# A change to a kernel

A Trainium2 kernel in raw Bass. Each change is traced through the code before it is run; then its result is given, and at the end why.

## The inputs

From the reference program:

~~~python
D_MODEL = 1024
BATCH = 1
SEQ = 512
DEPTH = 1
CHUNK = 64
N_MEM = 256
EPS = 1e-6
ROPE_THETA = 10000.0
NEG = -1e30
A_HEADS = 4
A_DK = 64
A_DV = 2 * A_DK
A_QK_W = A_HEADS * 2 * A_DK
A_WIDTH = A_HEADS * A_DV
Q_BLOCK = 128
B_HEADS = 8
B_DH = 64
B_WIDTH = B_HEADS * B_DH
B_LEFT_CHUNKS = 8
B_MAX_REL = 256
X_HEADS = 4
X_DH = D_MODEL // X_HEADS
D_FF = -(-(8 * D_MODEL) // (3 * 256)) * 256
OFF_QA = 0
OFF_KA = OFF_QA + A_QK_W
OFF_VA = OFF_KA + A_QK_W
OFF_QB = OFF_VA + A_WIDTH
OFF_KB = OFF_QB + B_WIDTH
OFF_VB = OFF_KB + B_WIDTH
OFF_GA = OFF_VB + B_WIDTH
OFF_GB = OFF_GA + D_MODEL
IN_COLS = OFF_GB + D_MODEL
GRID_W = 64
CTX_LEN = 256
D_HYENA = 512
D_GLA = D_MODEL - D_HYENA
GLA_HEADS = 4
GLA_DK = D_GLA // 2
GLA_DV = D_GLA
GLA_HEAD_DK = GLA_DK // GLA_HEADS
GLA_HEAD_DV = GLA_DV // GLA_HEADS
GATE_RANK = 16
GATE_NORMALIZER = 16.0
GLA_CHUNK = 64
SHORT_CONV = 3
FILTER_EMB = 33
FILTER_BANDS = (FILTER_EMB - 1) // 2
FILTER_HIDDEN = 64
FAST_DECAY_PCT = 0.3
def setup_inputs(seed=0):
    out = dict(first_inputs(seed))
    for name, value in second_inputs(seed + 1).items():
        if name != "x":
            out[name + "_2"] = value
    return out
def setup_inputs(seed=0):
    import zlib
    import numpy as np
    out = dict(_drawn_inputs(seed))
    spreads = {}
    factors = {'lam_k1': 3.595,
     'lam_q2': 3.807,
     'rel_bias': 8.0,
     'norm_cross_g': 8.0,
     'norm_mem_g': 6.595,
     'ctx_2': 3.68,
     'c_ctx_2': 4.791,
     'conv_b_2': 3.777,
     'gk_b_fwd_2': 8.0,
     'gk_w_bwd_2': 3.787,
     'gk_b_bwd_2': 8.0,
     'gla_norm_2': 8.0,
     'norm_ffn_g': 5.65,
     'norm_mlp_2': 3.799}
    for name, (base, spread) in spreads.items():
        noise = np.random.default_rng([zlib.crc32(name.encode()), seed]).standard_normal(out[name].shape)
        drawn = base * np.exp(spread * noise) if base else spread * noise
        out[name] = __import__('jax').numpy.asarray(drawn.astype(out[name].dtype))
    for name, factor in factors.items():
        out[name] = (out[name] * factor).astype(out[name].dtype)
    return out
~~~

## The kernel

This version passes the check below. Parts that the changes do not touch are left out, as marked.

~~~python
import collections
from contextlib import ExitStack
import concourse.bass as bass
import numpy as np
from concourse import mybir
ALU = mybir.AluOpType
ACT = mybir.ActivationFunctionType
AX = mybir.AxisListType
F32 = mybir.dt.float32
F32R = mybir.dt.float32r
P = 128
D = 1024
DT = D // P
S = 512
# ... lines 15 to 21 left out
B_HEADS, B_DH = 8, 64
X_HEADS = 4
D_FF = 2816
FT = D_FF // P
# ... lines 26 to 32 left out
RANK = 16
# ... lines 34 to 41 left out
HYP_FIRST = (4, 8, 5, 9, 6, 10, 7, 11, 0, 1)
HYP_LAST = (2, 3)
WEAVE = ([("hyp", i) for i in HYP_FIRST] + [("uu", 0), ("uu", 4), ("hyp", 2), ("uu", 1), ("uu", 5), ("hyp", 3)]
# ... lines 45 to 50 stand in the diff
            ("subln_g", 1), ("gla_norm_2", 1), ("hyena_bias_2", 4), ("gk_b_fwd_2", 2),
            ("gk_b_bwd_2", 2), ("c_2", 8), ("c_ctx_2", 8), ("b_ada_2", 48), ("conv_w_2", 36),
            ("conv_b_2", 12)]
VEC_AT, _at = {}, 0
for _name, _n in VEC_ROWS:
    VEC_AT[_name] = _at
# ... lines 57 to 59 left out
class Stage:
    def __init__(self, name, n, kt, source, ring=(0, 1, 2)):
        self.name, self.n, self.kt, self.source, self.ring = name, n, kt, source, ring
class Unit:
    def __init__(self, stage, i, u):
        self.stage, self.i, self.u = stage, i, u
        self.slot, self.turn = u % SLOTS, u // SLOTS
        self.out = self.bank = self.free = None
class Own:
    def __init__(self, eng, sem):
        self.eng, self.sem, self.n = eng, sem, 0
    def mark(self, ins):
        ins.then_inc(self.sem, 1)
        self.n += 1
    def settle(self):
        self.eng.wait_ge(self.sem, self.n)
    def step(self, ins):
        self.mark(ins)
        self.settle()
def build(nc, t, out):
    ctx = ExitStack()
    with ctx:
        top = [16896]
        def place(name, shape, dt=F32, at=None):
            size = int(np.prod(shape[1:])) * 4
            if at is None:
                at = top[0]
                top[0] += (size + 31) // 32 * 32
            assert at + size <= 229344, (name, at + size)
            return nc.alloc_sbuf_tensor_at(name, shape, dt, offset=at)
        def sem(name):
            return ctx.enter_context(nc.semaphore(name))
        raw = [place(f"raw{i}", [P, SLAB_KT, P]) for i in range(SLOTS)]
        WH = [place(f"WH{i}", [P, SLAB_KT, P], F32R) for i in range(SLOTS)]
        WL = [place(f"WL{i}", [P, SLAB_KT, P], F32R) for i in range(SLOTS)]
# ... lines 95 to 100 left out
        r = place("r", [P, S])
        acc = place("acc", [P, S])
        tmp = [place(f"tmp{i}", [P, S]) for i in range(4)]
        ident = place("ident", [P, P])
        ones = place("ones", [P, P])
        swap = place("swap", [P, P])
# ... lines 107 to 113 stand in the diff
        tiny = place("tiny", [P, 16])
        warm = place("warm", [P, 1])
        tok_r = place("tok_r", [P, 12])
        head_r4 = place("head_r4", [P, G_HEADS, ST])
        nrm = place("nrm", [P, HT])
        gate_w = place("gate_w", [2 * RANK, 2, 256])
        Z = (top[0] + 511) // 512 * 512
        def z(name, kb, shape, dt=F32):
            return place(name, shape, dt, at=Z + int(kb * 1024))
        def hz(name, kb, shape, dt=F32):
            return place(name, shape, dt, at=h_at + int(kb * 1024))
# ... lines 125 to 130 left out
        gates = z("gates", 48, [P, 2 * DT, S])
        tok = z("tok", 48, [P, ST, D])
        rope = z("rope", 64, [P, 2, S])
# ... lines 134 to 141 stand in the diff
        pA = [z(f"pA{i}", 64 + 4 * i, [P, 2, S]) for i in range(4)]
        attB = [z(f"attB{i}", kb, [P, ST, S]) for i, kb in enumerate((8, 32))]
        pB = [z(f"pB{i}", 96 + 2 * i, [P, S]) for i in range(4)]
# ... lines 145 to 160 left out
        oH = z("oH", 0, [P, DT, S], F32R)
        oL = z("oL", 16, [P, DT, S], F32R)
# ... lines 163 to 226 left out
        yH = hz("yH", 0, [P, DT, S], F32R)
        yL = hz("yL", 16, [P, DT, S], F32R)
        mH = [z(f"mH{i}", 32 * i, [P, DT, S], F32R) for i in range(2)]
        mL = [z(f"mL{i}", 32 * i + 16, [P, DT, S], F32R) for i in range(2)]
        final = z("final", 64, [P, ST, D])
# ... lines 232 to 238 stand in the diff
            v = w.rearrange("(k p) n -> p k n", p=P)[:, k0:k0 + kt, :]
            return lambda i: v[:, :, (i + c0) * P:(i + c0 + 1) * P]
# ... lines 241 to 243 left out
        w_ada = t["w_ada_2"][0].rearrange("(k p) n -> p k n", p=P)
        w_ckv = t["w_ckv"][0]
        gu = t["w_gate_up"][0].rearrange("(k p) n -> p k n", p=P)
# ... lines 247 to 251 left out
        stages = [
# ... lines 253 to 255 left out
            Stage("qkb", 8, DT, columns(w_in, c0=12), (0, 1)),
            Stage("gate", 16, DT, columns(w_in, c0=24), (0, 1)),
            Stage("up", 16, 4, pairs(up_a, up_b)),
            Stage("out", 8, DT, columns(t["w_out"][0])),
            Stage("mk", 8, DT, columns(w_ckv)),
            Stage("mv", 8, DT, columns(w_ckv, c0=8)),
# ... lines 262 to 268 stand in the diff
            Stage("sa", 5, 4, columns(t["k_dft"], kt=4)),
            Stage("sb", 4, 4, columns(t["k_dft"], kt=4, c0=4)),
            Stage("qp", 2, DT, columns(w_in2, c0=12)),
            Stage("ogp", 4, DT, columns(w_in2, c0=20)),
            Stage("grp", 1, DT, lambda i: gates_slab),
            Stage("kp", 2, DT, columns(w_in2, c0=14)),
# ... lines 275 to 279 left out
        ] + [Stage(f"m1_{q}", 8, DT, columns(w_m1, c0=8 * q)) for q in (0, 1)] + [
            Stage("m2_0", 8, DT, columns(w_m2, 0)),
            Stage("m1_2", 8, DT, columns(w_m1, c0=16)),
            Stage("m2_1", 8, DT, columns(w_m2, 8)),
            Stage("m1_3", 8, DT, columns(w_m1, c0=24)),
            Stage("m2_2", 8, DT, columns(w_m2, 16)),
            Stage("m2_3", 8, DT, columns(w_m2, 24)),
        ]
# ... lines 288 to 315 stand in the diff
            return at[name, 0].out
        width = lambda s_: 2 * RANK if s_.name == "grp" else P
        slab_in = [sem(f"slab_in{i}") for i in range(SLOTS)]
        high_done = sem("high_done")
        low_done = sem("low_done")
        unit_done = sem("unit_done")
        bank_free = sem("bank_free")
        res = {n: sem("res_" + n) for n in
               ("up", "out", "co", "gu", "dn2", "wo", "m1", "m2_3")}
        tok_in, const_in, vec_in, tables_in, rel_in = (
            sem(n) for n in ("tok_in", "const_in", "vec_in", "tables_in", "rel_in"))
        vec_t, vec_ok, x_t, x_sq, x_c, x_acc, stat_sum, stat_v, stat_r = (
            sem(n) for n in ("vec_t", "vec_ok", "x_t", "x_sq", "x_c", "x_acc", "stat_sum",
                             "stat_v", "stat_r"))
        row_kept = sem("row_kept")
        silu_c, rel_ok, rel_out, rel_back, rel_mm, bias_ok = (
# ... lines 332 to 343 stand in the diff
            sem(n) for n in ("y_ok", "silu_done", "mem_in", "own_v", "own_a", "mod_ok"))
        ctx_in, gla_in, filt_in = (sem(n) for n in ("ctx_in", "gla_in", "filt_in"))
        og_h, yc_ok, yc_h = (sem(n) for n in ("og_h", "yc_ok", "yc_h"))
        h_ok, y_high, head_n = sem("h_ok"), sem("y_high"), sem("head_n")
        mix_high, mem_high, sum_ok, mg_high, o_high, prod_ok, f_high, m_high = (
            sem(n) for n in ("mix_high", "mem_high", "sum_ok", "mg_high", "o_high", "prod_ok", "f_high", "m_high"))
        res_high = {n: sem("high_" + n) for n in ("out", "co")}
        res_sq = {n: sem("square_" + n) for n in ("out", "co", "dn2", "wo", "m2_3")}
        md_t, md_h, md_ok = (sem(n) for n in ("md_t", "md_h", "md_ok"))
        g_mm, g_y, g_ln, g_cum, g_ex, g_arg, g_qk, g_done = (
            sem("gla_" + n) for n in ("mm", "y", "ln", "cum", "ex", "arg", "qk", "done"))
        kend_mm, kend_kept, state_mm, state_ok, fb_mm, att_ok, o_mm, o_sq = (
            sem(n) for n in ("kend_mm", "kend_kept", "state_mm", "state_ok", "fb_mm", "att_ok", "o_mm", "o_sq"))
        gh_v, gh_r, gh_scaled, gh_turned, gh_y = (sem("gla_head_" + n) for n in ("v", "r", "scaled", "turned", "y"))
        f_mm, f_arg, f_sin, f_out = (sem("filt_" + n) for n in ("mm", "arg", "sin", "out"))
        ab_done, ab_sq, ab_h, ab_l, nsum_ok, nrm_mm, nrm_v, nrm_r = (
            sem(n) for n in ("ab_done", "ab_sq", "ab_h", "ab_l", "nsum_ok", "nrm_mm", "nrm_v", "nrm_r"))
        x_ok, x_moved, conv_t, tok_rr, rr_mm = (sem(n) for n in ("x_ok", "x_moved", "conv_t", "tok_rr", "rr_mm"))
        w_ok, wt_mm, wt_h, wt_l, y_t, y_h, y_l, yt_mm, y2_ok = (
            sem(n) for n in ("w_ok", "wt_mm", "wt_h", "wt_l", "y_t", "y_h", "y_l", "yt_mm", "y2_ok"))
        fin_h, fin_t, fin_c, fin_out = (sem(n) for n in ("fin_h", "fin_t", "fin_c", "fin_out"))
# ... lines 365 to 372 stand in the diff
        A_ITEMS, B_ITEMS, C_ITEMS = A_HEADS * ST, B_HEADS * ST, X_HEADS * ST
        AB = A_ITEMS + B_ITEMS
        HEAD_STEPS = (22, 26, 30, 34)
        STEPS = AB + 4
        def item(g):
# ... lines 378 to 383 stand in the diff
            k = with_half.index(g)
            return fill_units[k // 2], k % 2
        def cross_half(s_):
            return (at["cq", 3 + s_ // 2], s_ % 2) if s_ < 10 else (None, 0)
        FILL = [(at[name, i], p) for name, i in WEAVE for p in ((0, 1) if name == "hyp" else (None,))]
# ... lines 389 to 391 left out
        def ended_at(s_):
            un, part = FILL[s_ - 1] if 0 < s_ <= len(FILL) else (None, 0)
# ... lines 394 to 397 left out
        def _(sp):
            sp.dma_start(ident[:], t["k_square"][0]).then_inc(tok_in, 16)
            sp.dma_start(tok[:], t["x"][0].rearrange("(t p) d -> p t d", p=P)).then_inc(tok_in, 16)
            for k, dst in enumerate((swap, anti)):
                sp.dma_start(dst[:], t["k_square"][1 + k]).then_inc(const_in, 16)
            sp.dma_start(rel_ext[:, 0:REL], t["rel_bias"][0]).then_inc(rel_in, 16)
            for name, n in VEC_ROWS:
                c = VEC_AT[name]
# ... lines 406 to 408 left out
                    src = src.rearrange("a b -> (a b)") if len(src.shape) == 2 else src.rearrange("a b c -> (a b c)")
                sp.dma_start(vecload[c:c + n, side, :], src.rearrange("(n p) -> n p", p=P)).then_inc(vec_in, 16)
# ... lines 411 to 423 stand in the diff
                sp.dma_start(gate_w[d * RANK:(d + 1) * RANK, d, :], t[name][0]).then_inc(gla_in, 16)
            load(first_u("gate"), at["up", 3].u)
            sp.wait_ge(unit_done, first_u("up"))
            sp.dma_start(memtok[:], t["mem"][0].rearrange("(t p) d -> p t d", p=P)).then_inc(mem_in, 16)
            load(at["up", 3].u, at["cq", 3].u)
            sp.wait_ge(bank_free, first_out("cq"))
            sp.dma_start(ctxtok[:], t["ctx_2"][0].rearrange("(t p) d -> p t d", p=P)).then_inc(ctx_in, 16)
            load(at["cq", 3].u, first_u("kp"))
            sp.wait_ge(md_ok, 2 * DT)
            sp.dma_start(masks[:], t["k_square"][3:5].rearrange("k p c -> p k c")).then_inc(gla_in, 16)
            sp.dma_start(reset[:], t["k_reset"]).then_inc(gla_in, 16)
            load(first_u("kp"), len(U_))
            for tt in (2, 0, 3, 1):
                if tt < 2:
                    sp.wait_ge(fin_dve, tt + 1)
                else:
                    sp.wait_ge(fin_act, tt - 1)
                sp.dma_start(out[0][tt * P:(tt + 1) * P, :], final[:, tt, :]).then_inc(fin_out, 16)
            sp.wait_ge(fin_out, 64)
        @block.gpsimd
        def _(pool):
# ... lines 445 to 450 left out
            for un in U_:
                s_, n = un.stage, width(un.stage)
                pool.wait_ge(high_done, un.u + 1)
                pool.tensor_tensor(WL[un.slot][:, 0:s_.kt, 0:n], raw[un.slot][:, 0:s_.kt, 0:n],
                                   WH[un.slot][:, 0:s_.kt, 0:n].bitcast(F32),
                                   ALU.subtract).then_inc(low_done, 1)
        @block.scalar
        def _(act):
            own = Own(act, own_a)
            act.wait_ge(const_in, CONSTS_IN)
            def high(u):
                if u >= len(U_):
                    return
                un = U_[u]
                act.wait_ge(slab_in[un.slot], un.turn * 16 + 16)
                if u >= SLOTS:
                    act.wait_ge(unit_done, u - SLOTS + 1)
                s_, n = un.stage, width(un.stage)
                act.activation(WH[un.slot][:, 0:s_.kt, 0:n], raw[un.slot][:, 0:s_.kt, 0:n],
                               ACT.Copy).then_inc(high_done, 1)
# ... lines 471 to 532 left out
            def exp_ab(g):
                kind, n = item(g)
# ... lines 535 to 547 left out
            def keep_ab(m):
                kind, n = item(m)
# ... lines 550 to 555 left out
                dst = (attA if kind == "a" else attB)[h % 2]
# ... lines 557 to 559 left out
            for g in range(STEPS):
                if g < AB:
                    exp_ab(g)
                un, part = half_at(g)
# ... lines 564 to 604 left out
            def exp_c(n):
                act.wait_ge(maxed["c"], n + 1)
                if n >= 4:
                    act.wait_ge(turned["c"], n - 3)
                k = 2 * (n % 4)
                act.activation(pC[n % 4][:], bank(3 + n % 3, MEM), ACT.Exp, bias=tiny[:, k:k + 1], scale=1.0 / 16,
                               accum_out=tiny[:, 8 + k:9 + k]).then_inc(exped["c"], 1)
            def keep_c(m):
                h, qt = m // ST, m % ST
                act.wait_ge(turned["c"], m + 1)
                if h >= 2:
                    act.wait_ge(pv_done["c"], h - 1)
                act.activation(pcT[h % 2][:, :, qt * P:(qt + 1) * P],
                               bank(7, MEM).rearrange("p (t c) -> p t c", c=P), ACT.Copy).then_inc(kept["c"], 1)
            def high_c(h):
                act.wait_ge(pv_done["c"], h + 1)
# ... lines 621 to 625 left out
            for s_ in range(C_ITEMS + 2):
                if s_ < C_ITEMS:
                    exp_c(s_)
                un, part = cross_half(s_)
# ... lines 630 to 635 left out
            high_c(X_HEADS - 1)
            def context(un):
                squared(un, g="norm_ffn_g")
                prep_tile(MEM, 16, un.i, ctxT[:, un.i, :], ctx_sq)
# ... lines 640 to 654 stand in the diff
                if i % 2 == 0:
                    act.wait_ge(bank_free, un.out + 1)
                    act.activation(tmp[i // 2 % 3][:], tmp[i // 2 % 3][:], ACT.Silu).then_inc(silu_done, 1)
# ... lines 658 to 665 stand in the diff
                    act.dma_start(zT[:], t["k_z"]).then_inc(filt_in, 16)
                    act.dma_start(fw[0:EMB, 0, :], t["filt_w1_2"][0]).then_inc(filt_in, 16)
                    act.dma_start(fw[:, 1, :], t["filt_w2_2"][0]).then_inc(filt_in, 16)
                    act.dma_start(fw[:, 2, :], t["filt_w3_2"][0]).then_inc(filt_in, 16)
                    for k, name in enumerate(("filt_b1_2", "filt_b2_2", "filt_b3_2", "filt_freq_2")):
                        act.dma_start(fvec[:, k:k + 1], t[name].rearrange("a p -> p a")).then_inc(filt_in, 16)
# ... lines 672 to 687 stand in the diff
                    act.wait_ge(ab_done, tt + 1)
                    for j in range(2):
                        ins = act.activation(abH[:, j, tt, :], ab[j][:], ACT.Copy)
# ... lines 691 to 702 left out
            def keep_spec(un, dst, m=P):
                high(un.u + SLOTS)
                act.activation(dst, bank(un.bank, S, m), ACT.Copy).then_inc(bank_free, 1)
# ... lines 706 to 756 left out
            def conv_middle(un):
# ... lines 758 to 763 left out
                dst = x0c[:, tile, :] if tile < 4 else wk[:, tile - 4, :] if tile < 8 else tmp[2 + tile % 2][:]
# ... lines 765 to 855 left out
        def _(pe):
# ... lines 857 to 878 left out
            def unit(un, rh, rl, n=S, m=P, extra=None):
# ... lines 880 to 882 left out
                for dst, rh_, rl_, n_ in [(bank(un.bank, n, m), rh, rl, n)] + ([extra(un)] if extra else []):
                    k, kt = 0, un.stage.kt
# ... lines 885 to 913 left out
            def opening(name, rh, rl, order, ready, group):
                first = [at[name, j] for j in range(group)]
# ... lines 916 to 980 left out
            def score_ab(g):
                kind, n = item(g)
# ... lines 983 to 985 left out
                if kind == "a":
                    if n >= 2:
                        pe.wait_ge(exped["ab"], g - 1)
                    for c in range(2):
                        rows = slice(64 * c, 64 * c + 64)
                        ins = pe.matmul(ps[:, 3 + 2 * (n % 2) + c, 0:nk], qA[rows, h, q], kA[rows, h, 0:nk],
                                        start=True, stop=True)
                else:
# ... lines 994 to 997 left out
                    rows = slice(64 * (h % 2), 64 * (h % 2) + 64)
# ... lines 999 to 1001 left out
            def turn_ab(m):
                kind, n = item(m)
# ... lines 1004 to 1010 left out
            def weigh_ab(head):
                pe.wait_ge(kept["ab"], ST * (head + 1))
                if head < A_HEADS:
# ... lines 1014 to 1016 left out
                    v, c, rows, src = vA, slice(h * P, (h + 1) * P), slice(0, P), attA[h % 2]
                else:
# ... lines 1019 to 1023 left out
                    v, c, rows, src = vB, slice(h * B_DH, (h + 1) * B_DH), slice(64 * (h % 2), 64 * (h % 2) + 64), attB[h % 2]
# ... lines 1025 to 1031 left out
            for g in range(STEPS):
# ... lines 1033 to 1046 left out
                un, part = half_at(g)
# ... lines 1048 to 1073 left out
            def score_c(n):
                h, q = n // ST, slice(n % ST * P, (n % ST + 1) * P)
                if n >= 3:
                    pe.wait_ge(exped["c"], n - 2)
# ... lines 1078 to 1082 left out
                ins.then_inc(scored["c"], 1)
            def turn_c(m):
                pe.wait_ge(normed["c"], m + 1)
                if m:
                    pe.wait_ge(kept["c"], m)
                for b in range(2):
                    ins = pe.transpose(ps[:, 7, b * P:(b + 1) * P], pC[m % 4][:, b * P:(b + 1) * P], ident[:])
                ins.then_inc(turned["c"], 1)
# ... lines 1091 to 1097 stand in the diff
                        ins = pe.matmul(bank(b_), vc[:, b, c], pcT[h % 2][:, b, :], start=(b == 0), stop=(b == 1))
                ins.then_inc(pv_done["c"], 1)
            for i in range(3):
# ... lines 1101 to 1104 left out
            for s_ in range(C_ITEMS + 4):
                if s_ < C_ITEMS:
                    score_c(s_)
                un, part = cross_half(s_)
                if un:
# ... lines 1110 to 1122 stand in the diff
                m = s_ - 2
                if m >= ST and m % ST == 1:
# ... lines 1125 to 1133 stand in the diff
                if i < 2:
                    piece(un, oH, oL, (6, 7), 6, DT)
                else:
                    unit(un, oH, oL)
# ... lines 1138 to 1154 stand in the diff
                    pe.matmul(bank(6, S, HID), fw[0:EMB, 0, :], zT[:], start=True, stop=True).then_inc(f_mm, 1)
                else:
                    pe.wait_ge(f_sin, i)
                    pe.matmul(bank(6, S, HID), fw[:, i, :], fh[(i - 1) % 2][:], start=True, stop=True).then_inc(f_mm, 1)
            def filter_out(tt):
                pe.wait_ge(f_sin, 3)
                if tt >= 2:
                    pe.wait_ge(ab_done, tt - 1)
                for j in range(2):
# ... lines 1164 to 1182 stand in the diff
            for i in range(8):
# ... lines 1184 to 1192 stand in the diff
                unit(at["dn2", i], fH[:, 15:22], fL[:, 15:22])
                if i == 1:
# ... lines 1195 to 1217 left out
            def gate_mm(g):
                if g:
                    pe.wait_ge(g_y, g)
                else:
                    pe.wait_ge(bank_free, at["grp", 0].out + 1)
# ... lines 1223 to 1259 left out
            def states(k):
# ... lines 1261 to 1264 left out
                for half_ in range(2):
                    h = 2 * (g % 2) + half_
                    rows = slice(64 * half_, 64 * half_ + 64)
# ... lines 1268 to 1278 left out
            def scores_gla(h):
                rows = slice(64 * (h % 2), 64 * (h % 2) + 64)
# ... lines 1281 to 1291 left out
            def weigh_gla(h):
                rows = slice(64 * (h % 2), 64 * (h % 2) + 64)
# ... lines 1294 to 1375 left out
            for tt in range(ST):
                ins = pe.matmul(ps[:, 7, tt:tt + 1], acc[:, tt * P:(tt + 1) * P], ones[:, 0:1], start=True, stop=True,
                                skip_group_check=True)
            ins.then_inc(stat_sum, 1)
        @block.vector
        def _(dve):
# ... lines 1382 to 1393 left out
            def rest(src, dh, dl):
                return dve.tensor_tensor(dl, src, dh.bitcast(F32), ALU.subtract)
# ... lines 1396 to 1419 left out
            for c in range(2):
                own.step(dve.tensor_tensor(lam_parts[:, 2 * c, :], lam_parts[:, 2 * c, :], lam_parts[:, 2 * c + 1, :], ALU.mult))
                dve.reduce_sum(lam_s[:, c:c + 1], lam_parts[:, 2 * c, :], AX.X).then_inc(lam_ok, 1)
            dve.wait_ge(lam_exp, 1)
# ... lines 1424 to 1428 left out
            for i in range(9):
                if i < 8:
                    un = at["rope", i]
                    dve.wait_ge(unit_done, un.u + 1)
# ... lines 1433 to 1441 left out
            def times_r(dst, rr=r, n=S):
                def one(un):
                    dve.wait_ge(unit_done, un.u + 1)
                    dve.tensor_tensor(dst(un.i), bank(un.bank, n), rr[:, 0:n], ALU.mult).then_inc(bank_free, 1)
                return one
            def values(name, c0, rr=r, n=S):
                for i in range(st[name].n):
                    un = at[name, i]
                    dve.wait_ge(unit_done, un.u + 1)
                    if i >= 2:
# ... lines 1452 to 1460 stand in the diff
            gate_tile = times_r(lambda i: gates[:, i, :])
            def evict_ab(g):
                un, part = half_at(g)
                if part:
                    if un.stage.name == "qkb":
                        qk_tile(un)
                        return
                    if un.i == 0:
                        dve.wait_ge(pv_done["ab"], 3)
                    if un.i == 4:
                        dve.wait_ge(pv_done["ab"], 4)
                    gate_tile(un)
            def max_ab(g):
                kind, n = item(g)
                h, qt = n // ST, n % ST
                nk, k = (qt + 1) * P, 2 * (n % 4)
                dve.wait_ge(scored["ab"], g + 1)
                if kind == "a":
# ... lines 1479 to 1481 left out
                    dve.tensor_scalar(tiny[:, k:k + 2], tiny[:, k:k + 2], -(A_DK ** -0.5), None, ALU.mult).then_inc(maxed["ab"], 1)
                else:
                    if n >= 4:
                        dve.wait_ge(turned["ab"], g - 3)
# ... lines 1486 to 1489 left out
                    dve.tensor_scalar(tiny[:, k:k + 1], tiny[:, k:k + 1], -1.0, None, ALU.mult).then_inc(maxed["ab"], 1)
            def norm_ab(g):
                kind, n = item(g)
                nk, k = (n % ST + 1) * P, 2 * (n % 4)
                dve.wait_ge(exped["ab"], g + 1)
# ... lines 1495 to 1611 left out
            def max_c(n):
                k = 2 * (n % 4)
                dve.wait_ge(scored["c"], n + 1)
                own.step(dve.tensor_reduce(tiny[:, k:k + 1], bank(3 + n % 3, MEM), AX.X, ALU.max))
                dve.tensor_scalar(tiny[:, k:k + 1], tiny[:, k:k + 1], -1.0 / 16, None, ALU.mult).then_inc(maxed["c"], 1)
            def norm_c(n):
                k, p = 2 * (n % 4), pC[n % 4][:]
                dve.wait_ge(exped["c"], n + 1)
                own.step(dve.reciprocal(tiny[:, 8 + k:9 + k], tiny[:, 8 + k:9 + k]))
                dve.tensor_scalar(p, p, tiny[:, 8 + k:9 + k], None, ALU.mult).then_inc(normed["c"], 1)
            def out_c(h):
                dve.wait_ge(pv_done["c"], h + 1)
# ... lines 1624 to 1631 stand in the diff
                    max_c(s_)
                un, part = cross_half(s_ - 1) if s_ else (None, 0)
                if part:
# ... lines 1635 to 1646 left out
            for p in range(FT):
                gate_un, up_un = at["gu", 2 * p], at["gu", 2 * p + 1]
                dve.wait_ge(unit_done, gate_un.u + 1)
                dve.tensor_tensor(tmp[p % 3][:], bank(gate_un.bank), r[:], ALU.mult).then_inc(bank_free, 1)
                dve.wait_ge(unit_done, up_un.u + 1)
# ... lines 1652 to 1656 left out
                rest(tmp[3][:], fH[:, p, :], fL[:, p, :]).then_inc(res["gu"], 1)
                dve.wait_ge(res["gu"], p + 1)
# ... lines 1659 to 1671 left out
            def filter_rows(un_i):
                tt = un_i // 2
                if un_i % 2 == 0:
# ... lines 1675 to 1682 left out
                    dve.tensor_tensor(ab[1][:], hb[0][:], hb[1][:], ALU.subtract).then_inc(ab_done, 1)
# ... lines 1684 to 1694 left out
            residual("dn0", squares=False, after=filter_layer)
            own.step(dve.memset(nsum[:], 0.0))
# ... lines 1697 to 1707 stand in the diff
                own.mark(dve.scalar_tensor_tensor(gain[:, c, :], mod[:, m:m + DT, col], 1.0,
                                                  vec[:, VEC_AT[name]:VEC_AT[name] + DT], ALU.add, ALU.mult))
            own.settle()
            c = VEC_AT["norm_final_g"]
            own.step(dve.tensor_tensor(gain[:, 3, :], gain[:, 0, :], vec[:, c:c + DT], ALU.mult))
# ... lines 1713 to 1727 left out
            def modulate(n0, src, rr, n, which, shift, dh, dl):
                for k in range(DT + 1):
# ... lines 1730 to 1734 left out
                    if k >= 1:
                        q = k - 1
                        dve.wait_ge(md_h, n0 + k)
                        dve.scalar_tensor_tensor(dl[:, q, :], tmp[q % 3][:, 0:n], shift(q), dh[:, q, :].bitcast(F32),
                                                 ALU.add, ALU.subtract).then_inc(md_ok, 1)
                dve.wait_ge(md_ok, n0 + DT)
            modulate(0, x, bank(6), S, 3, lambda k: mod[:, k, 0:1], hH, hL)
            def copy_unit(name, i, dst, scale=1.0, also=None, m=P):
                un = at[name, i]
                dve.wait_ge(unit_done, un.u + 1)
# ... lines 1745 to 1826 left out
            def conv(un):
                tile, b3 = un.i, bank(un.bank).rearrange("p (r c) -> p r c", c=CHUNK)
                dst = x0c[:, tile, :] if tile < 4 else wk[:, tile - 4, :] if tile < 8 else tmp[2 + tile % 2][:]
# ... lines 1830 to 2026 left out
def kernel(**inputs):
# ... lines 2028 to 2039 left out
    outs = []
    for i, (shape, dtype) in enumerate(_OUTS):
        dt = _mybir.dt.from_np(_np.dtype(dtype))
        outs.append(nc.dram_tensor(f"out_{i}_dram", shape, dt, kind="ExternalOutput").ap())
# ... lines 2044 to 2047 left out
~~~

## The check

Each version is built for the chip and then run in the instruction-level simulator with its race detector on. The run must end, and the outputs must be finite and agree with the reference within bounds. A version can fail by a data race, a semaphore race, a deadlock, NaN or inf, wrong values, a read of memory that it has not written, or a refusal by the build. The simulator fills memory that was never written with NaN and refuses most reads of bytes that still belong to an earlier tile. The race detector takes semaphore waits and drains, with what follows from them, as order. Queue order serves between TensorE's matmuls and transposes, except in the row-tile case below; on another engine it does not order a compute instruction's write after an earlier compute instruction's read, whatever the distance. It also counts as data races, when nothing orders them, two engines on one PSUM bank and 32-partition quadrant, reads included; two matmuls from different row tiles of one tiling mode into one bank and quadrant; and two Pool instructions in which different Q7 cores both read or both write the same 16 partitions, the cores being counted from each operand's start partition. A wait on an engine's compute instruction covers its earlier compute instructions. Most reads of SBUF or PSUM bytes last written under another tensor's name are refused, padding included.

## Change 1, to the kernel above

~~~diff
--- before.py
+++ after.py
@@ -45,6 +45,7 @@
          + [("uu", i) for i in (2, 6, 3, 7)])
 STATE_ORDER = (0, 2, 1, 3)
 SLOTS = 3
+ADA_PARTS = 12
 SLAB_KT = 8
 VEC_ROWS = [("norm_mix_g", 8), ("norm_cross_g", 8), ("norm_mem_g", 8), ("norm_ffn_g", 8),
             ("norm_final_g", 8), ("norm_mix_2", 8), ("norm_mlp_2", 8), ("norm_final_2", 8),
@@ -107,7 +108,6 @@
         anti = place("anti", [P, P])
         vec = place("vec", [P, VECS])
         cS = place("cS", [P, DT, 2])
-        cR = place("cR", [P, DT, 4], F32R)
         mod = place("mod", [P, 48, 2])
         gain = place("gain", [P, 4, DT])
         lam_s = place("lam_s", [P, 8])
@@ -134,8 +134,9 @@
         vecload = z("vecload", 68, [P, 2, P])
         lam_parts = z("lam_parts", 70, [P, 4, A_DK])
         bias_t = z("bias_t", 80, [P, B_HEADS, S])
-        rows = [z(f"rows{i}", kb, [4, S]) for i, kb in enumerate((93, 89))]
-        mod_rows = hz("mod_rows", 0, [48, 4, P])
+        rows = [z(f"rows{i}", kb, [P, 256]) for i, kb in enumerate((93, 89))]
+        mod_rows = hz("mod_rows", 0, [64, 4, P])
+        ada_w = [z(f"ada_w{i}", kb, [P, DT, S]) for i, kb in enumerate((28, 72))]
         hankel = z("hankel", 0, [P, B_HEADS, S])
         rel_ext = z("rel_ext", 16, [B_HEADS, 768])
         attA = [z(f"attA{i}", 48 + 8 * i, [P, ST, S]) for i in range(2)]
@@ -232,7 +233,7 @@
         ps = ctx.enter_context(nc.psum_tensor("ps", [P, 8, S], F32))
         def bank(i, n=S, m=P):
             return ps[0:m, i, 0:n]
-        mod_dram = nc.dram_tensor("mod_rows_dram", (4, 6 * D), F32, kind="Internal")
+        mod_dram = nc.dram_tensor("mod_rows_dram", (P, 3 * D), F32, kind="Internal")
         x_dram = nc.dram_tensor("x_kept_dram", (P, DT, S), F32, kind="Internal")
         bias_dram = nc.dram_tensor("bias_ext", (B_HEADS, 768), F32, kind="Internal")
         def columns(w, k0=0, kt=DT, c0=0):
@@ -262,7 +263,6 @@
             Stage("cq", 8, DT, columns(t["w_cq"][0]), (0, 1)),
             Stage("co", 8, DT, columns(t["w_co"][0])),
             Stage("gu", 44, DT, pairs(gu[:, :, 0:D_FF], gu[:, :, D_FF:2 * D_FF])),
-            Stage("ada", 48, DT, lambda i: w_ada[:, 2 * (i % 4):2 * (i % 4) + 2, i // 4 * S:(i // 4 + 1) * S]),
             Stage("dn0", 8, 8, columns(t["w_down"][0], 0, 8)),
             Stage("dn1", 8, 7, columns(t["w_down"][0], 8, 7)),
             Stage("dn2", 8, 7, columns(t["w_down"][0], 15, 7)),
@@ -288,28 +288,21 @@
         st = {s_.name: s_ for s_ in stages}
         order = []
         for s_ in stages:
-            if s_.name in ("gu", "dn0"):
-                first = 0 if s_.name == "gu" else st["gu"].n
-                for i in range(s_.n):
-                    order.append((s_, i))
-                    if first + i < st["ada"].n:
-                        order.append((st["ada"], first + i))
-            elif s_.name == "hyp":
+            if s_.name == "hyp":
                 order += [(st[name], i) for name, i in WEAVE]
             elif s_.name == "ogp":
                 order += [(s_, 0), (s_, 1), (st["grp"], 0), (s_, 2), (s_, 3)]
-            elif s_.name not in ("ada", "uu", "grp"):
+            elif s_.name not in ("uu", "grp"):
                 order += [(s_, i) for i in range(s_.n)]
         U_ = [Unit(s_, i, u) for u, (s_, i) in enumerate(order)]
         at = {(un.stage.name, un.i): un for un in U_}
         outs, in_bank, made = 0, {}, collections.Counter()
         for un in U_:
-            if un.stage.name != "ada":
-                un.out, un.bank = outs, un.stage.ring[made[un.stage.name] % len(un.stage.ring)]
-                made[un.stage.name] += 1
-                un.free = in_bank.get(un.bank, 0)
-                outs += 1
-                in_bank[un.bank] = outs
+            un.out, un.bank = outs, un.stage.ring[made[un.stage.name] % len(un.stage.ring)]
+            made[un.stage.name] += 1
+            un.free = in_bank.get(un.bank, 0)
+            outs += 1
+            in_bank[un.bank] = outs
         def first_u(name):
             return at[name, 0].u
         def first_out(name):
@@ -332,12 +325,14 @@
             sem(n) for n in ("silu_c", "rel_ok", "rel_out", "rel_back", "rel_mm", "bias_ok"))
         rot_done, roped, v_turned, v_kept, sig_done = (
             sem(n) for n in ("rot_done", "roped", "v_turned", "v_kept", "sig_done"))
-        cond_ok, mod_in, mod_mm, lam_exp, lam_ok = (
-            sem(n) for n in ("cond_ok", "mod_in", "mod_mm", "lam_exp", "lam_ok"))
+        ada_done, mod_in, mod_mm, lam_exp, lam_ok = (
+            sem(n) for n in ("ada_done", "mod_in", "mod_mm", "lam_exp", "lam_ok"))
+        ada_in = sem("ada_in")
         row_out = [sem(f"row_out{i}") for i in range(2)]
-        scored, maxed, exped, normed, turned, kept, pv_done, pv_out = (
+        scored, maxed, exped, normed, turned, kept, pv_done = (
             {k: sem(f"{n}_{k}") for k in ("ab", "c")} for n in
-            ("scored", "maxed", "exped", "normed", "turned", "kept", "pv_done", "pv_out"))
+            ("scored", "maxed", "exped", "normed", "turned", "kept", "pv_done"))
+        pv_out = sem("pv_out")
         out_a, out_b = sem("out_a"), sem("out_b")
         head_sq, head_mm, head_v, head_r = (sem(n) for n in ("head_sq", "head_mm", "head_v", "head_r"))
         y_ok, silu_done, mem_in, own_v, own_a, mod_ok = (
@@ -365,8 +360,6 @@
         fin_dve, fin_act = sem("fin_scaled_dve"), sem("fin_scaled_act")
         STATS = ["x", "mem", "cross", "ctx", "ffn", "fin1", "mix2", "mlp2", "fin2"]
         stat_no = {n: i for i, n in enumerate(STATS)}
-        def wide(a):
-            return a[:].rearrange("p (a b) c -> p a (b c)", a=2)
         def vcol(name, i=0):
             c = VEC_AT[name]
             return vec[:, c + i:c + i + 1]
@@ -378,6 +371,8 @@
             return ("a", g) if g < A_ITEMS else ("b", g - A_ITEMS)
         fill_units = [at["qkb", i] for i in range(8)] + [at["gate", i] for i in range(16)]
         with_half = [g for g in range(STEPS) if g not in HEAD_STEPS]
+        def ada_after(i):
+            return i % 2 == 1 and 0 <= (i - 3) // 2 < ADA_PARTS
         def half_at(g):
             if g not in with_half:
                 return None, 0
@@ -411,13 +406,24 @@
             sp.dma_start(rope[:], t["k_rope"].rearrange("a p s -> p a s")).then_inc(tables_in, 16)
             for k, name in enumerate(("lam_q1", "lam_k1", "lam_q2", "lam_k2")):
                 sp.dma_start(lam_parts[:, k, :], t[name][0].partition_broadcast(P)).then_inc(tables_in, 16)
+            def load_ada(b, part):
+                if part == 0:
+                    if b < 2:
+                        sp.wait_ge(unit_done, first_u("gu"))
+                    else:
+                        sp.wait_ge(ada_done, b - 1)
+                    if b:
+                        sp.wait_ge(ada_in, 64 * b)
+                for k in (4 * part, 4 * part + 2):
+                    sp.dma_start(ada_w[b % 2][:, k:k + 2, :], w_ada[:, k:k + 2, b * S:(b + 1) * S]).then_inc(ada_in, 16)
             def load(lo, hi):
                 for un in U_[lo:hi]:
                     if un.u >= SLOTS:
                         sp.wait_ge(low_done, un.u - (SLOTS - 1))
                     s_ = un.stage
-                    dst = wide(raw[un.slot]) if s_.name == "ada" else raw[un.slot][:, 0:s_.kt, 0:width(s_)]
-                    sp.dma_start(dst, s_.source(un.i)).then_inc(slab_in[un.slot], 16)
+                    sp.dma_start(raw[un.slot][:, 0:s_.kt, 0:width(s_)], s_.source(un.i)).then_inc(slab_in[un.slot], 16)
+                    if s_.name == "gu" and 0 <= un.i - SLOTS < 2 * ADA_PARTS:
+                        load_ada((un.i - SLOTS) // 2, (un.i - SLOTS) % 2)
             load(0, first_u("gate"))
             sp.wait_ge(const_in, CONSTS_IN)
             for d, name in enumerate(("gk_w_fwd_2", "gk_w_bwd_2")):
@@ -640,15 +646,13 @@
             follow("co", context)
             stat("ctx", rc, MEM)
             stat("ffn", r)
-            def keep_rows(i):
-                if i % 4 == 3:
-                    b = i // 4
-                    if b >= 2:
-                        act.wait_ge(row_out[b % 2], 16 * (b // 2))
-                    act.wait_ge(unit_done, at["ada", i].u + 1)
-                    act.activation(rows[b % 2][:], bank(5, S, 4), ACT.Copy).then_inc(row_kept, 1)
-                    act.wait_ge(row_kept, b + 1)
-                    act.dma_start(mod_dram[:, b * S:(b + 1) * S], rows[b % 2][:]).then_inc(row_out[b % 2], 16)
+            def keep_rows(b):
+                if b >= 2:
+                    act.wait_ge(row_out[b % 2], 16 * (b // 2))
+                act.wait_ge(ada_done, b + 1)
+                act.activation(rows[b % 2][:], bank(5, 256), ACT.Copy).then_inc(row_kept, 1)
+                act.wait_ge(row_kept, b + 1)
+                act.dma_start(mod_dram[:, b * 256:(b + 1) * 256], rows[b % 2][:]).then_inc(row_out[b % 2], 16)
             for i in range(2 * FT):
                 un = at["gu", i]
                 high(un.u + SLOTS)
@@ -658,8 +662,8 @@
                 else:
                     act.wait_ge(prod_ok, i // 2 + 1)
                     act.activation(fH[:, i // 2, :], tmp[3][:], ACT.Copy).then_inc(f_high, 1)
-                high(at["ada", i].u + SLOTS)
-                keep_rows(i)
+                if ada_after(i - 1):
+                    keep_rows((i - 4) // 2)
             for i in range(8):
                 high(at["dn0", i].u + SLOTS)
                 if i == 0:
@@ -672,16 +676,17 @@
                     act.dma_start(fout[:], t["filt_wout_2"][0]).then_inc(filt_in, 16)
                 if i == 3:
                     act.dma_start(decay[:], t["k_decay"].rearrange("(t p) c -> p t c", p=P)).then_inc(filt_in, 16)
-                if i < 4:
-                    high(at["ada", 2 * FT + i].u + SLOTS)
-                    keep_rows(2 * FT + i)
                 if i in (2, 4, 6):
                     act.wait_ge(f_arg, i // 2)
                     act.activation(fh[(i // 2 - 1) % 2][:], ft[0][:], ACT.Sin).then_inc(f_sin, 1)
                 if i == 4:
                     for k in range(2):
                         act.wait_ge(row_out[k], 16 * 6)
-                    act.dma_start(mod_rows[:], mod_dram[:, :].rearrange("c (m p) -> m c p", p=P)).then_inc(mod_in, 16)
+                    for q in range(2):
+                        for e in range(2):
+                            first = 32 * (2 * q + e)
+                            act.dma_start(mod_rows[32 * e:32 * e + 24, 2 * q:2 * q + 2, :],
+                                          mod_dram[first:first + 2, :].rearrange("c (m p) -> m c p", p=P)).then_inc(mod_in, 16)
             def high_ab(un):
                 if un.i % 2:
                     tt = un.i // 2
@@ -1091,7 +1096,7 @@
             def weigh_c(h):
                 pe.wait_ge(kept["c"], ST * (h + 1))
                 if h:
-                    pe.wait_ge(pv_out["c"], 2 * h)
+                    pe.wait_ge(pv_out, 2 * h)
                 for j, b_ in enumerate((2, 6)):
                     c = slice((2 * h + j) * P, (2 * h + j + 1) * P)
                     for b in range(2):
@@ -1110,13 +1115,13 @@
                     half(un, part, hH, hL)
                 if s_ == 10:
                     begin(co0)
-                    pe.wait_ge(pv_out["c"], 2)
+                    pe.wait_ge(pv_out, 2)
                     piece(co0, oH, oL, (0, 1), 0, DT)
                 if s_ == 11:
                     begin(co1)
                     piece(co1, oH, oL, (0, 1), 0, DT)
                 if s_ in (14, 16):
-                    pe.wait_ge(pv_out["c"], 4)
+                    pe.wait_ge(pv_out, 4)
                     piece(co0 if s_ == 14 else co1, oH, oL, (2, 3), 2, DT)
                 if 0 <= s_ - 2 < C_ITEMS:
                     turn_c(s_ - 2)
@@ -1125,9 +1130,9 @@
                     weigh_c(m // ST - 1)
                 if s_ == 18:
                     for un in (co0, co1):
-                        pe.wait_ge(pv_out["c"], 6)
+                        pe.wait_ge(pv_out, 6)
                         piece(un, oH, oL, (4, 5), 4, DT)
-            pe.wait_ge(pv_out["c"], 2 * X_HEADS)
+            pe.wait_ge(pv_out, 2 * X_HEADS)
             pe.wait_ge(ctx_in, 16)
             for i in range(DT):
                 un = at["co", i]
@@ -1138,17 +1143,17 @@
                 prep_tile(ctxtok, 2, 16, i)
             pe.wait_ge(x_acc, 3 * DT)
             pe.matmul(bank(6, MEM), ones[:], ctx_acc[:], start=True, stop=True).then_inc(stat_sum, 1)
-            def ada(i):
-                un = at["ada", i]
-                pe.wait_ge(low_done, un.u + 1)
-                if i % 4 == 0 and i:
-                    pe.wait_ge(row_kept, i // 4)
-                for q in range(2):
-                    for w in (WH, WL):
-                        k = 2 * (i % 4) + q
-                        ins = pe.matmul(bank(5, S, 4), cR[:, k, :], wide(w[un.slot])[:, q, :],
-                                        start=(k == 0 and w is WH), stop=(k == DT - 1 and w is WL))
-                ins.then_inc(unit_done, 1)
+            def ada(b):
+                pe.wait_ge(ada_in, 64 * (b + 1))
+                if b:
+                    pe.wait_ge(row_kept, b)
+                for k in range(0, DT, 2):
+                    for q in range(2):
+                        for e in range(2):
+                            j = 32 * (2 * q + e)
+                            ins = pe.matmul(ps[j:j + 2, 5, 0:256], cS[:, k + q, :], ada_w[b % 2][:, k + q, e * 256:(e + 1) * 256],
+                                            start=(k == 0), stop=(k == DT - 2), skip_group_check=True)
+                ins.then_inc(ada_done, 1)
             def filter_mm(i):
                 if i == 0:
                     pe.wait_ge(filt_in, 16 * 9)
@@ -1164,19 +1169,18 @@
                     ins = pe.matmul(bank((3, 6)[tt % 2] + j), fh[0][:, tt * P:(tt + 1) * P],
                                     fout[:, j * D_HY:(j + 1) * D_HY], start=True, stop=True)
                 ins.then_inc(f_out, 1)
-            pe.wait_ge(cond_ok, 1)
+            pe.wait_ge(silu_c, 2)
             for i in range(2 * FT):
                 if i == 0:
                     opening("gu", hH, hL, tiles(), res["co"], 1)
                     stat("ffn", res["co"], DT)
                 else:
                     unit(at["gu", i], hH, hL)
-                ada(i)
+                if ada_after(i):
+                    ada((i - 3) // 2)
             pe.wait_ge(res["gu"], 15)
             for i in range(8):
                 unit(at["dn0", i], fH[:, 0:8], fL[:, 0:8])
-                if i < 4:
-                    ada(2 * FT + i)
                 if i in (1, 3, 5):
                     filter_mm(i // 2)
             filter_out(0)
@@ -1184,9 +1188,13 @@
                 unit(at["dn1", i], fH[:, 8:15], fL[:, 8:15])
                 if i in (1, 3, 5):
                     filter_out(i // 2 + 1)
-            pe.wait_ge(mod_in, 16)
-            for c in range(4):
-                ins = pe.transpose(ps[:, 5, c * 48:(c + 1) * 48], mod_rows[:, c, :], ident[0:48, 0:48])
+            pe.wait_ge(mod_in, 64)
+            for c in range(2):
+                for e in range(2):
+                    some = slice(32 * e, 32 * e + 24)
+                    for q in range(2):
+                        ins = pe.matmul(ps[:, 5, c * 48 + e * 24:c * 48 + e * 24 + 24], mod_rows[some, 2 * q + c, :], ident[some, some],
+                                        start=(q == 0), stop=(q == 1), skip_group_check=True)
             ins.then_inc(mod_mm, 1)
             pe.wait_ge(res["gu"], FT)
             for i in range(8):
@@ -1452,9 +1460,6 @@
                         dve.wait_ge(v_turned, c0 + i - 1)
                     dve.tensor_tensor(tmp[i % 2][:, 0:n], bank(un.bank, n), rr[:, 0:n], ALU.mult).then_inc(bank_free, 1)
                 dve.wait_ge(v_turned, c0 + st[name].n)
-            dve.wait_ge(silu_c, 2)
-            own.step(dve.tensor_scalar(cR[:, :, 0:2], cS[:], 1.0, None, ALU.mult))
-            dve.tensor_tensor(cR[:, :, 2:4], cS[:], cR[:, :, 0:2].bitcast(F32), ALU.subtract).then_inc(cond_ok, 1)
             values("va", 0)
             values("vb", 4)
             qk_tile = times_r(lambda i: (qB if i < 4 else kB)[:, i % 4, :])
@@ -1624,8 +1629,8 @@
                 dve.wait_ge(o_high, h + 1)
                 for j, b_ in enumerate((2, 6)):
                     c = 2 * h + j
-                    rest(bank(b_), oH[:, c, :], oL[:, c, :]).then_inc(pv_out["c"], 1)
-                dve.wait_ge(pv_out["c"], 2 * h + 2)
+                    rest(bank(b_), oH[:, c, :], oL[:, c, :]).then_inc(pv_out, 1)
+                dve.wait_ge(pv_out, 2 * h + 2)
             each("cq", query_tile, 0, 3)
             for s_ in range(C_ITEMS + 1):
                 if s_ < C_ITEMS:
@@ -1697,11 +1702,10 @@
             residual("dn1", squares=False, after=filter_rows)
             dve.wait_ge(mod_mm, 1)
             for c in range(2):
-                own.step(dve.tensor_tensor(mod[:, :, c], ps[:, 5, c * 48:(c + 1) * 48],
-                                           vec[:, VEC_AT["b_ada_2"]:VEC_AT["b_ada_2"] + 48], ALU.add))
-                ins = dve.tensor_tensor(mod[:, :, c], ps[:, 5, (2 + c) * 48:(3 + c) * 48], mod[:, :, c], ALU.add)
-                if c == 0:
-                    own.step(ins)
+                ins = dve.tensor_tensor(mod[:, :, c].rearrange("p (b e m) -> p e b m", e=2, m=2),
+                                        ps[:, 5, c * 48:(c + 1) * 48].rearrange("p (e b m) -> p e b m", e=2, m=2),
+                                        vec[:, VEC_AT["b_ada_2"]:VEC_AT["b_ada_2"] + 48].rearrange("p (b e m) -> p e b m", e=2, m=2),
+                                        ALU.add)
             ins.then_inc(mod_ok, 1)
             dve.wait_ge(mod_ok, 1)
             for c, (name, m, col) in enumerate((("norm_mix_2", 8, 0), ("norm_mix_2", 8, 1), ("norm_mlp_2", 32, 0))):
~~~

### Trace

1. The diff, in order.
   - `ADA_PARTS = 12` is added; `cR` is removed.
   - `rows` becomes [P, 256] at Z+93 and Z+89 KiB. `mod_rows` becomes [64, 4, P]. New `ada_w` is 2 × 16 KiB at Z+28 and Z+72.
   - `mod_dram` becomes (128, 3072).
   - Stage `ada` leaves the unit order, so its `unit_done`, slab and bank bookkeeping go.
   - `cond_ok` is replaced by `ada_done` and `ada_in`; `pv_out` becomes one semaphore; `wide` goes.
   - SP gains `load_ada`.
   - ACT `keep_rows(b)` reads `bank(5, 256)`, and `mod_rows` is reloaded by four DMAs.
   - PE `ada(b)` uses `cS` with `ada_w` into four partition groups of bank 5. The `mod_rows` turn becomes eight matmuls.
   - DVE drops the `cR` split, and the `mod` adds take new views.

2. `load_ada` trips. The condition `0 <= un.i - SLOTS < 24` covers gu 3 to 26, two per block, b = 0 to 11. Each part issues two DMAs, so a block adds 64 to `ada_in`. PE waits for `64 * (b + 1)`, and SP waits for `64 * b` before the next block starts, so no DMA of block b+1 can fill block b's count. This closes the semaphore question.

3. Overwriting of `ada_w`. Blocks 0 and 1 wait `unit_done >= first_u("gu")`, so every earlier unit, all of co included, has read its operands. `oL` spans Z+16 to Z+32 and overlaps `ada_w0` from 28; only co reads it late, and that wait covers it. Block 2 waits `ada_done >= 1`, and block 11 waits `ada_done >= 10`, which is ada(9), the last reader of that same buffer. Neighbours declared in the left-out lines cannot be checked.

4. Can SP, PE and ACT block each other? PE runs `ada((i-3)//2)` after gu 3, 5, ..., 25. For b = 0 it needs the loads attached to slabs 3 and 4, and slab 4 needs only the low part of slab 1. For b = 5 (PE i = 13), SP at slab 13 waits `ada_done >= 4`, that is ada(3) after gu 9, already behind. For b = 11, ada runs at i = 25, with loads at slabs 25 and 26; slab 25 waits for ada(9) at i = 21. ACT keeps rows at i = 4, 6, ..., 26 with b = (i-4)//2 = 0 to 11. ada(1) after gu 5 waits `row_kept >= 1`, made at ACT i = 4 from `ada_done >= 1`. No cycle appears in the printed lines.

5. Accumulation in `ada`. For q, e the output is partitions j = 32*(2q+e), so 0, 32, 64, 96, columns 0 to 255. Each gets k = 0, 2, 4, 6 with start at 0 and stop at 6. K is 128, so all four share the full row range and differ only in column tile. The Trainium skill's PSUM page says `first_mm` clears per bank and quadrant, so the four open groups do not clear one another. `cS` is guarded by `silu_c >= 2`.

6. Is the full-height read `bank(5, 256)` a read of unwritten PSUM? Only two partitions per quadrant are produced by `ada`. Yet `score_c` wrote banks `3 + n % 3` at width MEM = 256, bank 5 at n = 2, on all 128 partitions under the same tensor `ps`. The other lanes hold finite old scores, and only rows `first:first+2` are taken back from DRAM. The doubt is answered.

7. `rows` and DRAM. Each `row_out` receives 6 × 16 = 96, and `16 * 6` is awaited on both before the reload. Reuse at b = 2 waits for 16, at b = 11 for 80. `mod_dram` columns are 12 × 256 = 3072 = 24 × 128, so m is 24 and fits `32e : 32e+24`. The four DMAs give 64, matching `mod_in`.

8. Index map. Source column b*512 + e*256 + m*128 + p lands in row group (q, e), at column b*256 + m*128 + p. After the turn it sits at column c*48 + e*24 + 2b + m. DVE reads `(e b m)` from PSUM and writes `(b e m)` into `mod`, index 4b + 2e + m, which is right. Each view has three free dimensions and one PSUM input. The two column writes are disjoint, and the last one's increment covers the first.

9. The turn into bank 5. Its operands are `mod_rows[some, 2q+c, :]` and `ident[some, some]`, the output `ps[:, 5, ...]` on all 128 partitions. For e = 0, `some` is partitions 0:24, hence a 32-row tile at row 0. For e = 1 it is 32:56, hence a 32-row tile at row 32. Both run with the full 128 output columns of the array: one tiling mode, two row tiles.
   The sequence at c = 0 is e0q0, e0q1, e1q0, e1q1. Between e0q1 (columns 0:24) and e1q0 (columns 24:48) there is no wait; the only increment is on the last instruction. Do disjoint columns help? The PSUM page of the Trainium skill states that different row tiles may not access one bank at once and that software must synchronise them; a different address in the same bank and quadrant still collides. Both hit bank 5 in all four quadrants. Queue order does not serve across row tiles under the check. The replaced `pe.transpose` calls all used 48 rows from partition 0, so this hazard is new.

10. Start flags in that turn. Each (c, e) group has its two q steps adjacent, so a later start clears only bits of finished groups. The values alone would be correct if the instructions ran serially.

11. `pv_out` renaming. The printed producers and waiters all use the single semaphore with the old counts 2h, 2, 4, 6, 2 * X_HEADS and, on DVE, 2h + 2. This is neutral.

12. Weighing. The loads, counts, indices and PSUM groups of `ada` hold. The fault met with certainty on every schedule is e = 0 against e = 1 in the `mod_rows` turn, two unordered row tiles into bank 5. The race detector should report it before any output is compared.

Verdict before the run: it fails with a data race (chance of passing: 8 in 100).

### Result

The version failed with a data race.

~~~text
PsumBankConflict: PSUM bank conflict (core 0): PE WRITE(ps) and the earlier PE WRITE(ps) both use PSUM bank 5, partitions 0-31, and nothing orders them: the earlier instruction is PE instruction #4208 and engine PE is only synchronized with PE instructions through #4141. PSUM collision: two Tensor Engine matmuls from different row tiles (stationary operands at SBUF partitions 0 and 32, tiling mode 32x128) write the same PSUM bank quadrant (partitions 0-127 and 0-127) without ordering. The PE array runs different row tiles of one tiling mode concurrently; on trn2 this is NRT error 1004 (PSUM_COLLISION) at 4 or more fp32 columns per matmul and silently wrong sums at 1-2 columns.
Prior Instruction I-8617 :  PE Matmult out=[dt.float32@ps_set+2560:[[4096, 128], [1, 24]]] in=[dt.float32@ident_67_set:[[128, 24], [1, 24]], dt.float32@mod_rows_96_set+256:[[512, 24], [1, 128]]] start_tensor_calc=False stop_tensor_calc=True tile_size=(32, 128) tile_position=(0, 0) 
Current Instruction I-8618 :  PE Matmult out=[dt.float32@ps_set+2584:[[4096, 128], [1, 24]]] in=[dt.float32@ident_67_set+4128:[[128, 24], [1, 24]], dt.float32@mod_rows_96_set+16384:[[512, 24], [1, 128]]] start_tensor_calc=True stop_tensor_calc=False tile_size=(32, 128) tile_position=(32, 0) 
~~~

## Trying a fix

Step 9 of the trace found this fault. I-8617 is the e = 0, q = 1 matmul (PSUM offset 2560, row tile 0) and I-8618 the e = 1, q = 0 matmul (offset 2584, row tile 32). A repair needs a completed-instruction wait wherever `e` changes; making `e` the outer loop leaves one such place.

~~~diff
--- before.py
+++ after.py
@@ -1190,11 +1190,13 @@
                     filter_out(i // 2 + 1)
             pe.wait_ge(mod_in, 64)
-            for c in range(2):
-                for e in range(2):
-                    some = slice(32 * e, 32 * e + 24)
+            for e in range(2):
+                some = slice(32 * e, 32 * e + 24)
+                if e:
+                    pe.wait_ge(mod_mm, 1)
+                for c in range(2):
                     for q in range(2):
                         ins = pe.matmul(ps[:, 5, c * 48 + e * 24:c * 48 + e * 24 + 24], mod_rows[some, 2 * q + c, :], ident[some, some],
                                         start=(q == 0), stop=(q == 1), skip_group_check=True)
-            ins.then_inc(mod_mm, 1)
+                ins.then_inc(mod_mm, 1)
             pe.wait_ge(res["gu"], FT)
             for i in range(8):
@@ -1701,5 +1703,5 @@
             own.step(dve.memset(nsum[:], 0.0))
             residual("dn1", squares=False, after=filter_rows)
-            dve.wait_ge(mod_mm, 1)
+            dve.wait_ge(mod_mm, 2)
             for c in range(2):
                 ins = dve.tensor_tensor(mod[:, :, c].rearrange("p (b e m) -> p e b m", e=2, m=2),
~~~

The four matmuls of row tile 0 finish before PE passes `mod_mm >= 1`, and only then does row tile 32 write bank 5. The second increment follows that wait, so it cannot race with it, and DVE now waits for 2. Each q pair stays adjacent, so the start flags remain sound. The risks are a left-out waiter on `mod_mm`, which is unlikely, and a second fault hidden by this one, such as an overlap of `ada_w` with a left-out tensor. Chance of passing: 82 in 100.

The patched version passed the check.

The pass confirms the order between the two row tiles and the counts 1 and 2 on `mod_mm`. It also clears the feared left-out waiter and overlap under this check; the patched version was not run on a chip. The patch cures the fault and gives up only the overlap of the `e` halves. "A repair needs a completed-instruction wait" is too strong: both halves loaded into one row tile would need none.

## Why change 1 failed

The rule is that matmuls from different row tiles of one mode may not write one PSUM bank and quadrant unless a wait or a drain orders them; separate columns do not help. The message states it, and so does the PSUM page of the Trainium skill. Before the change, each `pe.transpose` read 48 rows from partition 0, so no second row tile was in play. A chip would be harmed: that page measured error 1004 for such writes at 4 or more fp32 columns per matmul, and these write 24.

The trace in hindsight. The forecast before the first run was right, and step 9 decided it.

The deciding steps 9 and 10 hold.

Step 3 left the neighbours of `ada_w` to left-out lines, and step 4 tested only printed ones. The pass of the patched version, whose patch leaves those lines alone, settles both under the checker, as it does the full-height read of step 6 and the index map of step 8.

To carry over. When a matmul or transpose is split over operands that start at different 32-partition rows, check whether the resulting row tiles of one tiling mode write one PSUM bank and quadrant with no wait or drain between them; disjoint columns and queue order do not protect them.
